# A change to a kernel

A Trainium2 kernel in Tile. Each change is traced through the code before it is run; then its result is given, and at the end why.

## The inputs

From the reference program:

~~~python
D_MODEL = 1024
BATCH = 1
SEQ = 1024
DEPTH = 1
DEC_BATCH = 8
DEC_SEQ = 1
PAST_LEN = 8192
PAGE_SIZE = 128
SSM_WIDTH = D_MODEL // 2
SSM_GROUP = 16
SSM_GROUPS = SSM_WIDTH // SSM_GROUP
SSM_STATE = 64
SGU_WIDTH = D_MODEL // 2
SGU_CHUNK = 128
SGU_HEADS = 4
SGU_HEAD_DIM = SGU_WIDTH // SGU_HEADS
D_FF = 4 * D_MODEL
PLE_DIM = 256
IN_COLS = SSM_WIDTH + 2 * SGU_WIDTH + 2 * D_MODEL
DN_ALPHA = float((2 * DEPTH) ** 0.25)
DN_BETA = float((8 * DEPTH) ** -0.25)
LN_EPS = 1e-5
kernel_name = "s5_gmlp_gated_hybrid_step"
_first_inputs = setup_inputs
_narrow_inputs = setup_inputs
~~~

The reference program's inputs, by name, type and shape:

~~~text
x_prompt: float32 [1, 1024, 1024]
x_sample: float32 [8, 1, 1024]
state_ssm_re: float32 [1, 8, 32, 64]
state_ssm_im: float32 [1, 8, 32, 64]
p_prompt: float32 [1, 1, 1024, 256]
p_sample: float32 [1, 8, 1, 256]
w_in: float32 [1, 1024, 3584]
b_in: float32 [1, 3584]
ssm_lambda_re: float32 [1, 32, 64]
ssm_lambda_im: float32 [1, 32, 64]
ssm_log_dt: float32 [1, 32]
ssm_b_re: float32 [1, 32, 64, 16]
ssm_b_im: float32 [1, 32, 64, 16]
ssm_c_re: float32 [1, 32, 16, 64]
ssm_c_im: float32 [1, 32, 16, 64]
ssm_d: float32 [1, 512]
w_glu: float32 [1, 512, 512]
b_glu: float32 [1, 512]
sgu_ln_g: float32 [1, 512]
sgu_ln_b: float32 [1, 512]
sgu_w: float32 [1, 4, 128, 128]
sgu_b: float32 [1, 4, 128]
w_branch_a: float32 [1, 512, 1024]
w_branch_b: float32 [1, 512, 1024]
w_out: float32 [1, 1024, 1024]
b_out: float32 [1, 1024]
ln1_g: float32 [1, 1024]
ln1_b: float32 [1, 1024]
w_up: float32 [1, 1024, 4096]
b_up: float32 [1, 4096]
w_down: float32 [1, 4096, 1024]
b_down: float32 [1, 1024]
w_ple: float32 [1, 256, 1024]
w_ple_gate: float32 [1, 1024, 1024]
b_ple_gate: float32 [1, 1024]
ln2_g: float32 [1, 1024]
ln2_b: float32 [1, 1024]
~~~

## The kernel

This version passes the check below. Parts that the changes do not touch are left out, as marked.

~~~python
from contextlib import ExitStack
import math
import numpy as np
import concourse.bass as bass
import concourse.tile as tile
from concourse import mybir
from concourse._compat import with_exitstack
F32 = mybir.dt.float32
F32R = mybir.dt.float32r
I32 = mybir.dt.int32
AF = mybir.ActivationFunctionType
ALU = mybir.AluOpType
PSUM = bass.MemoryType.PSUM
DRAM = bass.MemoryType.DRAM
D = 1024
SEQ = 1024
NS = 8
NTOK = SEQ + NS
NT = 3
TT = NTOK // NT
KD = D // 128
DFF = 4096
FB = DFF // 128
G = 32
ALPHA = float(2.0 ** 0.25)
# ... lines 26 to 31 stand in the diff
def _layout():
    n = 0
    for name, w in (
        ("b_ua", 4), ("b_ub", 4), ("b_v", 4), ("b_ga", 8), ("b_gb", 8), ("b_glu", 4), ("b_out", 8),
        ("ln1_g", 8), ("ln1_b", 8), ("b_up", FB), ("b_down", 8), ("b_pg", 8),
        ("ln2_g", 8), ("ln2_b", 8), ("lam_re", 16), ("lam_im", 16), ("log_dt", 16),
        ("ssm_d", 16), ("w00", 4), ("sb0", 4),
    ):
        _COLS[name] = (n, w)
        n += w
    return n
NVEC = _layout()
@with_exitstack
def hybrid_step_kernel(ctx: ExitStack, tc: tile.TileContext, i, o):
    nc = tc.nc
    V = nc.vector
    S = nc.scalar
# ... lines 49 to 60 stand in the diff
        return p.tile([128, NTOK] if shape is None else shape, dt, tag=tag, name=name or tag)
    def stt(eng, out, in0, sc, in1, op0, op1):
        eng.scalar_tensor_tensor(out=out, in0=in0, scalar=sc, in1=in1, op0=op0, op1=op1)
    def tt(eng, out, a, b, op):
        eng.tensor_tensor(out=out, in0=a, in1=b, op=op)
    def ts(eng, out, a, s1, s2, op0, op1):
        eng.tensor_scalar(out=out, in0=a, scalar1=s1, scalar2=s2, op0=op0, op1=op1)
    def ts1(eng, out, a, s1, op0):
        eng.tensor_scalar(out=out, in0=a, scalar1=s1, scalar2=None, op0=op0)
    vec = cpool.tile([128, NVEC], F32, tag="vec", name="vec")
    ident = cpool.tile([128, 128], F32, tag="ident", name="ident")
    ones = cpool.tile([128, 128], F32, tag="ones", name="ones")
    def col(name, j=0):
        n, _ = _COLS[name]
        return vec[:, n + j:n + j + 1]
    def cols(name):
        n, w = _COLS[name]
        return vec[:, n:n + w]
    def split(hi, lo, src, hi_eng="act"):
        if hi_eng == "act":
            S.activation(out=hi, in_=src, func=AF.Copy)
        else:
            V.tensor_copy(out=hi, in_=src)
        tt(V, lo, src, hi.bitcast(F32), ALU.subtract)
    def wsl(w, j):
        return (w[:, 0, j * 128:(j + 1) * 128], w[:, 1, j * 128:(j + 1) * 128])
    def mm3(out, ws, xs, t0, n, start=True, stop=True):
        last = len(ws) - 1
        for k in range(len(ws)):
            wh, wl = ws[k]
            xh, xl = xs[k]
            sl = slice(t0, t0 + n)
            T.matmul(out, wh, xh[:, sl], start=(start and k == 0), stop=False)
            T.matmul(out, wh, xl[:, sl], start=False, stop=False)
            T.matmul(out, wl, xh[:, sl], start=False, stop=(stop and k == last))
    def big():
        return psb.tile([128, 3, 512], F32, tag="big", name="big")
    def fv(ps):
        return ps[:, :, 0:TT]
    def f3(u):
        return u.rearrange("p (t n) -> p t n", t=NT)
    def mm_full(ws, xs, t0=0, n=NT):
        ps = big()
        last = len(ws) - 1
        for k in range(len(ws)):
            wh, wl = ws[k]
            ah, al = xs[k]
            for w_, x_, st_, sp_ in ((wh, ah, k == 0, False), (wh, al, False, False),
                                     (wl, ah, False, k == last)):
                for t in range(t0, t0 + n):
                    T.matmul(ps[:, t, 0:TT], w_, x_[:, t * TT:(t + 1) * TT], start=st_, stop=sp_)
        return ps
    class Stream:
        SPL, RAW = 3, 6
        def __init__(self):
            self.src, self.raw, self.tiles = [], {}, {}
            self.nd = self.ns = 0
        def dma(self, upto):
            while self.nd < len(self.src) and self.nd <= upto:
                raw = rawp.tile([128, 1024], F32, tag="raw", name="raw")
                nc.sync.dma_start(out=raw, in_=self.src[self.nd])
                self.raw[self.nd] = raw
                self.nd += 1
        def split(self, upto):
            while self.ns < len(self.src) and self.ns <= upto:
                self.dma(self.ns)
                w = hlp.tile([128, 2, 1024], F32R, tag="hl", name="hl")
                split(w[:, 0, :], w[:, 1, :], self.raw.pop(self.ns))
                self.tiles[self.ns] = w
                self.ns += 1
                self.dma(min(self.ns - 1 + 3, upto + 3))
        def get(self, idx):
            self.split(idx + self.SPL)
            return self.tiles.pop(idx)
    st = Stream()
    names = []
    def reg(name, ap):
        names.append(name)
        st.src.append(ap)
    for m in range(4):
        reg(("ua", m), i["w_ua"][m])
    for m in range(16):
        reg(("gate", m), i["w_gate"][m])
    for m in range(4):
        reg(("v", m), i["w_v"][m])
    for m in range(4):
        reg(("ub", m), i["w_ub"][m])
    for m in range(2):
        reg(("glu", m), i["w_glu"][m])
    for m in range(8):
        reg(("pab", m), i["w_pab"][m])
# ... lines 152 to 175 stand in the diff
    ud = [dram.tile([128, NTOK], F32, tag=f"ud{k}", name=f"ud{k}") for k in range(4)]
    yd = [dram.tile([128, NTOK], F32, tag=f"yd{k}", name=f"yd{k}") for k in range(4)]
    kp = [dram.tile([16, 8, 240], F32, tag=f"kp{k}", name=f"kp{k}") for k in range(4)]
    gd = [dram.tile([128, NTOK], F32, tag=f"gd{k}", name=f"gd{k}") for k in range(16)]
    xh = [unit(f"A{k}", F32R, name=f"xh{k}") for k in range(KD)]
    xl = [unit(f"A{8 + k}", F32R, name=f"xl{k}") for k in range(KD)]
    xs = list(zip(xh, xl))
    ssm_ctx = ExitStack()
    sp = ssm_ctx.enter_context(tc.tile_pool(name="ssm", bufs=1))
    sp2 = ssm_ctx.enter_context(tc.tile_pool(name="ssm2", bufs=2))
    xtags = ["O", "T", "M", "Y", "O", "T", "L", "Sst"]
    xn = [0]
    xraw = {}
    def dma_x(t, k0, n):
        tg = xtags[xn[0] % 8]
        raw = (sp2 if tg in "OT" else sp).tile([128, n, TT], F32, tag=tg, name="xraw")
        xn[0] += 1
        nc.sync.dma_start(out=raw, in_=i["xT"][k0:k0 + n, :, t * TT:(t + 1) * TT].rearrange("k p n -> p k n"))
        xraw[t, k0] = raw
    def split_x(t, k0, n):
        sl = slice(t * TT, (t + 1) * TT)
        for j in range(n):
            k = k0 + j
            split(xh[k][:, sl], xl[k][:, sl], xraw[t, k0][:, j, :], "act" if k % 2 else "dve")
    V.memset(ones, 1.0 / D)
    wps = pss.tile([128, 512], F32, tag="sm", name="wps")
    for _ in range(11):
        T.matmul(wps[:, 0:128], ones, ones, start=True, stop=True)
    w0 = rawp.tile([128, 1024], F32, tag="raw", name="raw")
    h0_ = hlp.tile([128, 2, 1024], F32R, tag="hl", name="hl")
    for k in range(2):
        c = slice(k * 512, (k + 1) * 512)
        dma_x(0, k, 1)
        nc.sync.dma_start(out=w0[:, c], in_=i["w_ua"][0][:, c])
    for k in range(2):
        c = slice(k * 512, (k + 1) * 512)
        V.tensor_copy(out=xh[k][:, 0:TT], in_=xraw[0, k][:, 0, :])
        S.activation(out=h0_[:, 0, c], in_=w0[:, c], func=AF.Copy)
        tt(V, xl[k][:, 0:TT], xraw[0, k][:, 0, :], xh[k][:, 0:TT].bitcast(F32), ALU.subtract)
        tt(V, h0_[:, 1, c], w0[:, c], h0_[:, 0, c].bitcast(F32), ALU.subtract)
    st.tiles[0] = h0_
# ... lines 217 to 232 left out
    def uw_sl(m, k):
        c0 = (k % 2) * 512 + m * 128
# ... lines 235 to 239 left out
    cur = [None, 3]
# ... lines 241 to 246 left out
        S.activation(out=ubuf[m][:, t * TT:(t + 1) * TT], in_=r, func=AF.Identity, bias=col("b_ua", m))
    def ua_kouter(t):
        sl = slice(t * TT, (t + 1) * TT)
        rr = [region(t, m) for m in range(4)]
        for k in range(KD):
            for m in range(4):
                wh, wl = uw_sl(m, k)
# ... lines 254 to 264 left out
    for m in range(4):
        r_ = region(1, m)
        mm3(r_, [uw_sl(m, k) for k in range(KD)], xs, TT, TT)
# ... lines 268 to 278 left out
    def sm(shape=(128, 16), dt=F32, tag=None):
        cnt[0] += 1
        return sp.tile(list(shape), dt, tag=tag or f"s{cnt[0]}", name=f"s{cnt[0]}")
# ... lines 282 to 302 left out
        V.tensor_copy(out=ki, in_=k)
# ... lines 304 to 357 left out
    V.reciprocal(out=den, in_=den)
# ... lines 359 to 398 left out
    V.tensor_copy(out=er[:, 1, :], in_=pwr[:, 8, :])
    V.tensor_copy(out=ei[:, 1, :], in_=pwi[:, 8, :])
# ... lines 401 to 408 left out
    def setup_dve(q):
# ... lines 410 to 412 left out
        for g2 in range(2):
            pr = slice(64 * g2, 64 * g2 + 64)
# ... lines 415 to 447 left out
        for ri, src in enumerate((car, nai)):
# ... lines 449 to 453 left out
        ps = pss.tile([128, 512], F32, tag="sm", name="kps")
# ... lines 455 to 460 left out
        S.activation(out=kz[:, :, 1:8, :], in_=psv[:, :, 1:8, :], func=AF.Copy)
# ... lines 462 to 468 left out
        Tt = sp2.tile([128, 8, 128], F32, tag="T", name="Tt")
# ... lines 470 to 476 left out
            ps = pss.tile([128, 512], F32, tag="sm", name="tps")
# ... lines 478 to 481 left out
    def load_u(q):
        U = sp2.tile([128, 8, UC], F32, tag="U", name="U")
        Uq[q] = U
        src = ud[q].rearrange("(g c) x -> c g x", g=8)
# ... lines 486 to 497 left out
    def ssm_S(q):
# ... lines 499 to 501 left out
        done = 0
        for n in (3, 3, 2):
            ps = pss.tile([128, 512], F32, tag="sm", name="sps")
# ... lines 505 to 539 left out
        V.tensor_copy(out=cr_[:, 0, :], in_=er[:, 8, :])
        V.tensor_copy(out=cr_[:, 1, :], in_=ei[:, 8, :])
# ... lines 542 to 552 left out
        V.tensor_copy(out=C[:, :, :, 1:17], in_=Lv[:, :, :, :, 7])
# ... lines 554 to 558 left out
        V.tensor_copy(out=outst[:, :, g8], in_=C[:, :, :, 16])
# ... lines 560 to 591 left out
    def ssm_y(q):
        Hst = stS[q // 2]
        Y = sp.tile([128, 8, HC], F32, tag="Y", name="Y")
        done = 0
        for n in (3, 3, 2):
            ps = pss.tile([128, 512], F32, tag="sm", name="yps")
# ... lines 598 to 605 left out
        dst = yd[q].rearrange("(g c) x -> c g x", g=8)
# ... lines 607 to 612 left out
    for mp in range(2):
# ... lines 614 to 622 left out
    def gate_tile(m, t):
        if t == 0:
            gps[m] = (W("gate", m), big())
        w, ps = gps[m]
        mm3(ps[:, t, 0:TT], [wsl(w, k) for k in range(KD)], xs, t * TT, TT)
        if t == NT - 1:
            sg = unit(f"T{m % 2}", name="sg")
            S.activation(out=f3(sg), in_=fv(ps), func=AF.Sigmoid,
                         bias=col("b_ga" if m < 8 else "b_gb", m % 8))
# ... lines 632 to 668 left out
    for slot in range(48):
# ... lines 670 to 674 left out
    pools["B"] = ctx.enter_context(tc.tile_pool(name="unitsB", bufs=1))
# ... lines 676 to 685 left out
    RS_K = -0.375 * C1 ** 5
    def rsqrt_(y, x, a, b):
        yi = y.bitcast(I32)
        V.tensor_scalar(out=yi, in0=x.bitcast(I32), scalar1=1, scalar2=None,
                        op0=ALU.logical_shift_right)
        ts(V, yi, yi, -1.0, 1595932665.0, ALU.mult, ALU.add)
        tt(V, a, y, y, ALU.mult)
        tt(V, b, a, x, ALU.mult)
        stt(V, y, b, -2.38924456, y, ALU.add, ALU.mult)
        tt(V, a, y, y, ALU.mult)
        tt(V, b, a, x, ALU.mult)
        stt(V, a, b, -RS_A, b, ALU.add, ALU.mult)
        stt(V, y, a, RS_B, y, ALU.add, ALU.mult)
# ... lines 699 to 708 left out
    def y_in(m):
        r_ = unit(f"T{m % 2}", name="yr")
        nc.sync.dma_start(out=r_, in_=yd[m])
        S.activation(out=yt[m][:, 0:SEQ].rearrange("p (n s j) -> p s n j", s=8, n=8),
                     in_=r_[:, 0:SEQ].rearrange("p (s n j) -> p s n j", s=8, n=8),
                     func=AF.Gelu_apprx_tanh)
        S.activation(out=yt[m][:, SEQ:NTOK], in_=r_[:, SEQ:NTOK], func=AF.Gelu_apprx_tanh)
# ... lines 716 to 718 left out
        ps = mm_full([wsl(w, k) for k in range(KD)], xs)
        u = unit(f"B{m}", name=f"vf{m}")
        S.activation(out=f3(u), in_=fv(ps), func=AF.Gelu_apprx_tanh, bias=col("b_v", m))
# ... lines 722 to 729 left out
        ps = pss.tile([128, 512], F32, tag="sm", name="vps")
# ... lines 731 to 733 left out
        S.activation(out=v, in_=ps[0:np_, :], func=AF.Copy)
        V.bn_stats(out=vst[0:np_, n, :], in_=v)
        V.bn_aggr(out=vmv[0:np_, n, :], in_=vst[0:np_, n, :])
# ... lines 737 to 755 left out
        ps = big()
# ... lines 757 to 773 left out
        ps = big()
# ... lines 775 to 793 left out
        S.activation(out=f3(ubt[m]), in_=fv(ps), func=AF.Gelu_apprx_tanh, bias=col("b_ub", m))
# ... lines 795 to 807 left out
    for m in range(4):
        if m % 2 == 0:
            w = W("glu", m // 2)
        ps = mm_full([wsl(w, 4 * (m % 2) + k) for k in range(4)], yhl)
        sg = unit(f"T{m % 2}", name="sg")
        S.activation(out=f3(sg), in_=fv(ps), func=AF.Sigmoid, bias=col("b_glu", m))
# ... lines 814 to 821 left out
    mg = []
# ... lines 823 to 843 left out
    def ln_steps(src, t0, n, total, tmpu, gname, bname, fin):
        sl = slice(t0, t0 + n)
        y = total[:, sl]
        a, b, x = (tmpu[:, k * TT:k * TT + n] for k in range(3))
        pm = pss.tile([128, 512], F32, tag="sm", name="mps")
        mean = pm[:, 0:n]
        T.matmul(mean, ones, total[:, sl], start=True, stop=True)
        for m in range(8):
            tt(V, src[m][:, sl], src[m][:, sl], mean, ALU.subtract)
            part, eng = ((y, P), (x, V))[m % 2]
            if m < 2:
                S.activation(out=part, in_=src[m][:, sl], func=AF.Square)
            else:
                sq = (a, b)[m % 2]
                S.activation(out=sq, in_=src[m][:, sl], func=AF.Square)
                tt(eng, part, part, sq, ALU.add)
            if m % 4 == 3:
                yield
        yield
        pv = pss.tile([128, 512], F32, tag="sm", name="vps")
        var = pv[:, 0:n]
        T.matmul(var, ones, y, start=True, stop=False)
        T.matmul(var, ones, x, start=False, stop=True)
        yield
        ts1(V, x, var, EPS, ALU.add)
        rsqrt_(y, x, a, b)
        yield
        for m in range(8):
            s_ = src[m][:, sl]
            stt(V, s_, s_, col(gname, m), y, ALU.mult, ALU.mult)
            S.activation(out=s_, in_=s_, func=AF.Identity, scale=RS_K, bias=col(bname, m))
            if fin is not None:
                fin(m, sl)
            if m % 4 == 3:
                yield
    def ln_last(src, t0, n, total, tmpu, gname, bname, fin, step_):
        sl = slice(t0, t0 + n)
        xs_ = [s_[:, sl] for s_ in src]
        a, b, x = (tmpu[:, k * TT:k * TT + n] for k in range(3))
        d2, dl = (tmpv[:, k * TT:k * TT + n] for k in range(2))
        y, ssq = total[:, sl], tmpv[:, 2 * TT:2 * TT + n]
        q4, q5, q6 = (tmpw[:, k * TT:k * TT + n] for k in range(3))
        if step_ < 7:
            if step_ == 4:
                pm = pss.tile([128, 512], F32, tag="sm", name="mps")
                T.matmul(pm[:, 0:n], ones5, y, start=True, stop=True)
                V.tensor_copy(out=dl, in_=pm[:, 0:n])
            for m in (range(5) if step_ == 4 else (step_,)):
                tt(V, xs_[m], xs_[m], dl, ALU.subtract)
                sq = (ssq, a, b, a, q4, q5, q6)[m]
                S.activation(out=sq, in_=xs_[m], func=AF.Square)
                if 0 < m < 4:
                    tt(P, ssq, ssq, sq, ALU.add)
                elif m > 4:
                    tt(V, q4, q4, sq, ALU.add)
            return
        pm = pss.tile([128, 512], F32, tag="sm", name="mps")
        pv = pss.tile([128, 512], F32, tag="sm", name="vps")
        tt(V, xs_[7], xs_[7], dl, ALU.subtract)
        S.activation(out=b, in_=xs_[7], func=AF.Square)
        for m in (5, 6):
            T.matmul(pm[:, 0:n], ones, xs_[m], start=(m == 5), stop=False)
        for k, sq in enumerate((ssq, q4)):
            T.matmul(pv[:, 0:n], ones, sq, start=(k == 0), stop=False)
        T.matmul(pm[:, 0:n], ones, xs_[7], start=False, stop=True)
        T.matmul(pv[:, 0:n], ones, b, start=False, stop=True)
        S.activation(out=d2, in_=pm[:, 0:n], func=AF.Square)
        S.activation(out=dl, in_=pm[:, 0:n], func=AF.Copy)
        stt(V, x, pv[:, 0:n], EPS, d2, ALU.add, ALU.subtract)
        for m in range(8):
            tt(P, xs_[m], xs_[m], dl, ALU.subtract)
        rsqrt_(y, x, a, b)
        for m in range(8):
            stt(V, xs_[m], xs_[m], col(gname, m), y, ALU.mult, ALU.mult)
            if m in (7,):
                ts(V, xs_[m], xs_[m], RS_K, col(bname, m), ALU.mult, ALU.add)
            else:
                S.activation(out=xs_[m], in_=xs_[m], func=AF.Identity, scale=RS_K, bias=col(bname, m))
            fin(m, sl)
    class Queue:
        def __init__(self):
            self.q = []
        def add(self, gen):
            self.q.append(gen)
        def pull(self, n=1):
            while n and self.q:
                try:
                    next(self.q[0])
                    n -= 1
                except StopIteration:
                    self.q.pop(0)
# ... lines 935 to 1109 stand in the diff
    def kslices(w, nm):
        k, n = w.shape
        return np.ascontiguousarray(
            w.reshape(k // 128, 128, n // 128, 128).transpose(2, 1, 0, 3)).reshape(n // 128, 128, k)
    def colv(v):
        return v.reshape(-1, 128).T
    d = {}
    def order(x):
        return x.reshape(8, 16, CH, -1).transpose(0, 2, 1, 3).reshape(SEQ, -1)
    xp = order(A["x_prompt"][0])
    X = np.concatenate([xp, A["x_sample"][:, 0, :]], axis=0)
    d["xT"] = np.ascontiguousarray(X.T).reshape(KD, 128, NTOK)
    pp = order(A["p_prompt"][0, 0])
    PP = np.concatenate([pp, A["p_sample"][0, :, 0, :]], axis=0)
    d["pT"] = np.ascontiguousarray(PP.T).reshape(2, 128, NTOK)
    w_in = A["w_in"][0]
    d["w_ua"] = w_in[:, 0:512].reshape(4, 2, 128, 512).transpose(0, 2, 1, 3).reshape(4, 128, 1024)
    d["w_ub"] = kslices(w_in[:, 512:1024], 4)
    d["w_v"] = kslices(w_in[:, 1024:1536], 4)
    d["w_gate"] = kslices(w_in[:, 1536:3584], 16)
    d["w_glu"] = kslices(A["w_glu"][0], 4).reshape(2, 2, 128, 512).transpose(0, 2, 1, 3).reshape(2, 128, 1024)
# ... lines 1131 to 1142 stand in the diff
    vec = np.zeros((128, NVEC), f)
    def put(name, v, rows=128):
        n, w = _COLS[name]
        vec[:rows, n:n + w] = v
    put("b_ua", colv(b_in[0:512]))
    put("b_ub", colv(b_in[512:1024]))
    put("b_v", colv(b_in[1024:1536]))
    put("b_ga", colv(b_in[1536:2560]))
    put("b_gb", colv(b_in[2560:3584]))
    put("b_glu", colv(A["b_glu"][0]))
    for n in ("b_out", "ln1_g", "ln1_b", "b_up", "b_down", "ln2_g", "ln2_b"):
        put(n, colv(A[n][0]))
    put("b_pg", colv(A["b_ple_gate"][0]))
    put("lam_re", sep(A["ssm_lambda_re"][0]))
    put("lam_im", sep(A["ssm_lambda_im"][0]))
    put("log_dt", sep(np.repeat(A["ssm_log_dt"][0][:, None], 64, axis=1)))
    put("ssm_d", A["ssm_d"][0].reshape(16, 2, 16).transpose(1, 2, 0).reshape(32, 16), 32)
    put("w00", A["sgu_w"][0][:, 0, 0][None, :])
    put("sb0", A["sgu_b"][0][:, 0][None, :])
    d["vec"] = vec
    def sepb(x):
        return x.reshape(16, 2, 64, 16).transpose(1, 2, 0, 3).reshape(128, 16, 16)
# ... lines 1165 to 1167 left out
    def seph(x):
        return x.reshape(NS, 16, 2, 64).transpose(2, 3, 1, 0).reshape(128, 16, NS)
# ... lines 1170 to 1172 left out
    perm = np.arange(128).reshape(16, 8).T.reshape(128)
    sb = A["sgu_b"][0][:, perm].reshape(512)
    bc = np.concatenate([A["sgu_ln_g"][0], A["sgu_ln_b"][0], sb])
    d["bcv"] = np.repeat(bc[None, :], 128, axis=0)
    wt = A["sgu_w"][0][:, perm][:, :, perm].transpose(2, 0, 1).reshape(128, 512)
    mask = np.tril(np.ones((128, 128), f))[perm][:, perm].T
    d["sgu_w"] = np.concatenate([wt, mask], axis=1)
    return {k: np.ascontiguousarray(v, dtype=f) for k, v in d.items()}
_OUTS = {"o_y": (KD, 128, NTOK), "o_state": (128, 2, 16), "o_sstate": (128, 2, 16, NS), "o_v": (NS, 512)}
# ... lines 1182 to 1201 left out
~~~

## The check

Each version is built for the chip and then run in the instruction-level simulator with its race detector on. The run must end, and the outputs must be finite and agree with the reference within bounds. A version can fail by a data race, a semaphore race, a deadlock, NaN or inf, wrong values, a read of memory that it has not written, or a refusal by the build. The simulator fills memory that was never written with NaN and refuses most reads of bytes that still belong to an earlier tile. Tile gives a tile its slot at its first write; tiles of one tag take their slots in the order in which the code first writes them, while other ready work may be reordered; a deadlock over slots is found when the kernel is built. The race detector takes semaphore waits and drains, with what follows from them, as order. Queue order serves between TensorE's matmuls and transposes, except in the row-tile case below; on another engine it does not order a compute instruction's write after an earlier compute instruction's read, whatever the distance. It also counts as data races, when nothing orders them, two engines on one PSUM bank and 32-partition quadrant, reads included; two matmuls from different row tiles of one tiling mode into one bank and quadrant; and two Pool instructions in which different Q7 cores both read or both write the same 16 partitions, the cores being counted from each operand's start partition. A wait on an engine's compute instruction covers its earlier compute instructions. Most reads of SBUF or PSUM bytes last written under another tensor's name are refused, padding included.

## Change 1, to the kernel above

~~~diff
--- before.py
+++ after.py
@@ -26,6 +26,8 @@
 EPS = 1e-5
 CH = 8
 NCH = SEQ // CH
+HF = NTOK // 2
+QT = HF // 2
 UC = NCH + 2 * NS
 HC = NCH + NS
 _COLS = {}
@@ -49,12 +51,13 @@
     P = nc.gpsimd
     T = nc.tensor
     cpool = ctx.enter_context(tc.tile_pool(name="const", bufs=1))
-    rawp = ctx.enter_context(tc.tile_pool(name="raw", bufs=3))
+    rawp = ctx.enter_context(tc.tile_pool(name="raw", bufs=4))
     hlp = ctx.enter_context(tc.tile_pool(name="hl", bufs=4))
     dram = ctx.enter_context(tc.tile_pool(name="dram", bufs=1, space=DRAM))
     ua_pool = ctx.enter_context(tc.tile_pool(name="unitsA", bufs=1))
     pss = ctx.enter_context(tc.tile_pool(name="pss", bufs=2, space=PSUM))
-    psb = ctx.enter_context(tc.tile_pool(name="psb", bufs=2, space=PSUM))
+    psb_ctx = ExitStack()
+    psb = psb_ctx.enter_context(tc.tile_pool(name="psb", bufs=2, space=PSUM))
     pools = {"A": ua_pool}
     def unit(tag, dt=F32, shape=None, name=None):
         p = pools["B"] if tag[0] == "B" else pools["A"]
@@ -152,24 +155,13 @@
     for p_ in range(2):
         for m in range(8):
             reg(("out", p_, m), i["w_out"][m])
-    for m in range(2):
-        reg(("ple", m), i["w_ple"][m])
-    for p_ in range(2):
-        for m in range(8):
-            reg(("pg", p_, m), i["w_pg"][m])
-    NG = FB // 4
-    for f in range(4):
-        reg(("up", f), i["w_up"][f])
-    for g in range(NG - 2):
-        reg(("up", 4 * g + 4), i["w_up"][4 * g + 4])
-        for mp in range(4):
-            reg(("down", g, mp), i["w_down"][g * 4 + mp])
-        for j in range(1, 4):
-            reg(("up", 4 * g + 4 + j), i["w_up"][4 * g + 4 + j])
-    for f in range(28, 32):
-        reg(("up", f), i["w_up"][f])
-    for m in range(4):
-        reg(("dl", m), i["w_dl"][m])
+    for m in range(8):
+        reg(("pg", 0, m), i["w_pg"][m])
+    PGO = (0, 4, 1, 5, 2, 6, 3, 7)
+    for j, m in enumerate(PGO):
+        if j % 4 == 0:
+            reg(("ple", j // 4), i["w_ple"][j // 4])
+        reg(("pg", 1, m), i["w_pg"][m])
     order = {n: k for k, n in enumerate(names)}
     def W(*name):
         return st.get(order[name])
@@ -935,175 +927,460 @@
         def drain(self):
             self.pull(1 << 30)
     lnq = Queue()
+    psb_ctx.close()
+    psq = ctx.enter_context(tc.tile_pool(name="psq", bufs=3, space=PSUM))
+    def region2():
+        return psq.tile([128, 2, 512], F32, tag="q", name="q")
+    def rv(ps):
+        return ps[:, :, 0:QT]
+    def h2(u):
+        return u.rearrange("p (j n) -> p j n", j=2)
+    def mm_half(ps, ws, xs_, start=True, stop=True):
+        last = len(ws) - 1
+        for k in range(len(ws)):
+            wh, wl = ws[k]
+            ah, al = xs_[k]
+            for w_, x_, st_, sp_ in ((wh, ah, start and k == 0, False), (wh, al, False, False),
+                                     (wl, ah, False, stop and k == last)):
+                for j in range(2):
+                    T.matmul(ps[:, j, 0:QT], w_, x_[:, j * QT:(j + 1) * QT], start=st_, stop=sp_,
+                             skip_group_check=True)
     pre = [unit(f"A{m}", name=f"pre{m}") for m in range(8)]
     ssum = unit("T0", name="ssum")
     tmpu = unit("T1", name="lnt")
     xtag = ["B12", "B17", "B18", "B19"]
     xrs = {}
     passes = [(p_, m) for p_ in range(2) for m in range(8)]
-    tiles = {0: (0, 1), 1: (1, 2)}
-    def mm_pass(ws, xs_, t0, n):
-        if n > 1:
-            return mm_full(ws, xs_, t0, n)[:, t0:t0 + n, 0:TT]
-        r_ = big()[:, 0, 0:TT]
-        mm3(r_, ws, xs_, t0 * TT, TT)
-        return r_.unsqueeze(1)
+    half = lambda p_: slice(p_ * HF, (p_ + 1) * HF)
+    quarter = lambda j: slice(j * QT, (j + 1) * QT)
     def load_xr(j):
         if j < len(passes):
             p_, m = passes[j]
-            t0, n = tiles[p_]
             xr = unit(xtag[j % 4], name="xr")
-            nc.sync.dma_start(out=xr[:, 0:n * TT], in_=i["xT"][m][:, t0 * TT:(t0 + n) * TT])
+            nc.sync.dma_start(out=xr[:, 0:HF], in_=i["xT"][m][:, half(p_)])
             xrs[j] = xr
+    b1tags = {(0, m): t_ for m, t_ in enumerate(
+        ["A12", "A13", "A14", "A15", "B8", "B9", "B10", "B11"])}
+    b1tags.update({(1, m): t_ for m, t_ in enumerate(
+        ["A8", "A9", "A10", "A11", "B0", "B1", "B2", "B3"])})
+    xb = {}
+    def x1_split(m, sl):
+        p_ = sl.start // HF
+        if (p_, m) not in xb:
+            xb[p_, m] = unit(b1tags[p_, m], F32R, [128, 2, HF], name=f"xb{p_}_{m}")
+        o_ = slice(sl.start - p_ * HF, sl.stop - p_ * HF)
+        u = xb[p_, m]
+        split(u[:, 0, o_], u[:, 1, o_], pre[m][:, sl], "act" if m % 2 else "dve")
+    def xops(tiles):
+        return [(u[:, 0, :], u[:, 1, :]) for u in tiles]
     load_xr(0)
     load_xr(1)
     for j, (p_, m) in enumerate(passes):
         w = W("out", p_, m)
         load_xr(j + 2)
-        t0, n = tiles[p_]
-        sl = slice(t0 * TT, (t0 + n) * TT)
-        xr = xrs.pop(j)[:, 0:n * TT]
+        sl = half(p_)
+        xr = xrs.pop(j)[:, 0:HF]
         S.activation(out=xr, in_=xr, func=AF.Identity, scale=ALPHA, bias=col("b_out", m))
-        ps = mm_pass([wsl(w, k) for k in range(KD)], mg, t0, n)
-        v3 = lambda u: u.rearrange("p (t n) -> p t n", n=TT)
-        tt(V, v3(pre[m][:, sl]), ps, v3(xr), ALU.add)
+        ps = region2()
+        mm_half(ps, [wsl(w, k) for k in range(KD)], [(a[:, sl], b[:, sl]) for a, b in mg])
+        tt(V, h2(pre[m][:, sl]), rv(ps), h2(xr), ALU.add)
         if m == 1:
             tt(P, ssum[:, sl], pre[0][:, sl], pre[1][:, sl], ALU.add)
         elif m > 1:
             tt(P if m < 7 else V, ssum[:, sl], ssum[:, sl], pre[m][:, sl], ALU.add)
         if p_ == 0 and m == 7:
-            lnq.add(ln_steps(pre, 0, TT, ssum, tmpu, "ln1_g", "ln1_b", None))
-            cur[1] = 3
+            for q in range(2):
+                lnq.add(ln_steps(pre, q * QT, QT, ssum, tmpu, "ln1_g", "ln1_b", x1_split))
         if p_ == 1:
-            lnq.pull(1)
+            lnq.pull(2)
+    lnq.drain()
+    for q in range(2, 4):
+        lnq.add(ln_steps(pre, q * QT, QT, ssum, tmpu, "ln1_g", "ln1_b", x1_split))
+    acctags = ["B4", "B5", "B6", "B7", "B13", "B14", "B15", "B16"]
     ph = []
     for k in range(2):
-        praw = unit(f"B{8 + k}", name=f"praw{k}")
+        praw = unit(acctags[6 + k], name=f"praw{k}")
         nc.sync.dma_start(out=praw, in_=i["pT"][k])
-        a, b = unit(f"A{12 + k}", F32R, name=f"ph{k}"), unit(f"A{14 + k}", F32R, name=f"pl{k}")
+        a, b = unit(xtag[2 * k], F32R, name=f"ph{k}"), unit(xtag[2 * k + 1], F32R, name=f"pl{k}")
         split(a, b, praw)
         ph.append((a, b))
-    x1tags = ["B0", "B1", "B2", "B3", "B4", "B5", "B6", "B7", "A8", "A9", "A10", "A11",
-              "B13", "B14", "B15", "B16"]
-    x1hl = [(unit(x1tags[2 * m], F32R, name=f"x1h{m}"), unit(x1tags[2 * m + 1], F32R, name=f"x1l{m}"))
-            for m in range(8)]
-    acctags = ["B10", "B11", "B8", "B9", "B12", "B17", "B18", "B19"]
     acc = [unit(acctags[m], name=f"acc{m}") for m in range(8)]
+    accd = [dram.tile([128, NTOK], F32, tag=f"accd{m}", name=f"accd{m}") for m in range(8)]
+    def pg(p_, m):
+        w = W("pg", p_, m)
+        ps = region2()
+        mm_half(ps, [wsl(w, k) for k in range(KD)], xops([xb[p_, k] for k in range(KD)]))
+        S.activation(out=h2(acc[m][:, half(p_)]), in_=rv(ps), func=AF.Sigmoid, bias=col("b_pg", m))
+    for m in range(8):
+        pg(0, m)
+        lnq.pull(3)
     lnq.drain()
-    def x1_split(m, sl):
-        split(x1hl[m][0][:, sl], x1hl[m][1][:, sl], pre[m][:, sl], "act" if m % 2 else "dve")
+    ttags = [["T0", "T1", "B4", "B13"], ["A0", "A4", "B5", "B14"], ["A1", "A5", "B6", "B15"],
+             ["A2", "A6", "B7", "B16"]]
+    acctags = ["B4", "B5", "B6", "B7", "B13", "B14", "B15", "B16"]
+    xq = {n: [None] * 4 for n in ("11", "21", "22", "T1", "T2", "T3", "T4")}
+    for k in range(4):
+        xq["11"][k], xq["21"][k], xq["22"][k] = xb[0, k], xb[0, k + 4], xb[1, k + 4]
+    def x1_comb(k):
+        b11, b12 = pre[k][:, half(0)], pre[k][:, half(1)]
+        b21, b22 = pre[k + 4][:, half(0)], pre[k + 4][:, half(1)]
+        tt(V, b11, b12, b11, ALU.subtract)
+        tt(V, b12, b22, b12, ALU.subtract)
+        tt(V, b22, b22, b11, ALU.subtract)
+        tt(V, b21, b21, b22, ALU.subtract)
+        for n, src, tg in zip(("T1", "T2", "T3", "T4"), (b11, b22, b12, b21), ttags[k]):
+            u = unit(tg, F32R, [128, 2, HF], name=f"x{n}_{k}")
+            split(u[:, 0, :], u[:, 1, :], src, "act" if n in ("T1", "T3") else "dve")
+            xq[n][k] = u
+    for j, m in enumerate(PGO):
+        if j % 4 == 0:
+            wp = W("ple", j // 4)
+        pg(1, m)
+        for p_ in range(2):
+            ps = region2()
+            mm_half(ps, [wsl(wp, 2 * (j % 4) + k) for k in range(2)],
+                    [(a[:, half(p_)], b[:, half(p_)]) for a, b in ph])
+            tt(V, h2(acc[m][:, half(p_)]), h2(acc[m][:, half(p_)]), rv(ps), ALU.mult)
+        stt(V, acc[m], pre[m], ALPHA, acc[m], ALU.mult, ALU.add)
+        nc.sync.dma_start(out=accd[m], in_=acc[m])
+        if j % 2:
+            x1_comb(m - 4)
+    PROD = {"P1": "11", "P2": "21", "P3": "22", "P4": "T4", "P5": "T1", "P6": "T2", "P7": "T3"}
+    hd = [dram.tile([7, 2, 128, HF], F32, tag=f"hd{k}", name=f"hd{k}") for k in range(8)]
+    HD = {"11": 0, "21": 1, "22": 2, "T1": 3, "T3": 4, "T2": 5, "T4": 6}
+    C5 = slice(0, 512)
+    D5 = slice(512, 1024)
+    UPO = [("P1", 0, C5), ("P5", 0, D5), ("P6", 1, C5), ("P3", 1, D5), ("P7", 2, C5), ("P2", 2, D5),
+           ("P4", 3, D5)]
+    NP = FB // 2
+    wq = {}
+    done = [0]
+    def raw_():
+        return rawp.tile([128, 1024], F32, tag="raw", name="raw")
+    def hl_():
+        return hlp.tile([128, 2, 1024], F32R, tag="hl", name="hl")
+    upr = {}
+    def up_prep(n):
+        p, t = n // 4, n % 4
+        if t == 0:
+            ra, rb, rc, rd = (raw_() for _ in range(4))
+            upr[p] = (ra, rb, rc, rd)
+            nc.sync.dma_start(out=ra[:, C5], in_=i["w_up"][p][:, C5])
+            nc.sync.dma_start(out=rd, in_=i["w_up"][p + NP])
+            nc.sync.dma_start(out=rc[:, D5], in_=i["w_up"][p][:, D5])
+        ra, rb, rc, rd = upr[p]
+        if t == 0:
+            tt(V, ra[:, D5], rd[:, C5], rd[:, D5], ALU.add)
+        elif t == 1:
+            tt(V, rb[:, C5], ra[:, D5], ra[:, C5], ALU.subtract)
+            tt(V, rb[:, D5], rc[:, D5], rb[:, C5], ALU.subtract)
+        elif t == 2:
+            tt(V, rc[:, C5], ra[:, C5], rd[:, C5], ALU.subtract)
+        w = hl_()
+        c = D5 if t == 3 else slice(0, 1024)
+        split(w[:, 0, c], w[:, 1, c], (ra, rb, rc, rd)[t][:, c])
+        wq[n] = w
+    def up_ahead(n):
+        while done[0] < 4 * NP and done[0] <= n:
+            up_prep(done[0])
+            done[0] += 1
+    free = ["A3", "A7"] + [b1tags[1, k] for k in range(4)] + xtag
+    ptags, htags = free[0:2], (free[2:6], free[6:10])
+    def up_pair(p):
+        tg = htags[p % 2]
+        hA, hB, tA, tB = (unit(tg[k], F32, [128, 2, HF], name=nm)
+                          for k, nm in enumerate(("hA", "hB", "tA", "tB")))
+        pu = unit(ptags[0], F32, [128, 2, HF], name="pu")
+        p5 = unit(ptags[1], F32, [128, 2, HF], name="p5")[:, 0]
+        p1s, u2s = pu[:, 0], pu[:, 1]
+        b1, b2 = col("b_up", p), col("b_up", p + NP)
+        a, c, b = region2(), region2(), region2()
+        ps = {"P1": a, "P6": a, "P7": a, "P4": a, "P5": c, "P3": c, "P2": b}
+        for nm, t, cs_ in UPO:
+            up_ahead(4 * p + t + 3)
+            w = wq[4 * p + t]
+            c0 = cs_.start
+            mm_half(ps[nm], [(w[:, 0, c0 + 128 * k:c0 + 128 * k + 128],
+                              w[:, 1, c0 + 128 * k:c0 + 128 * k + 128]) for k in range(4)],
+                    xops(xq[PROD[nm]]), start=nm in ("P1", "P5", "P2"))
+            r_ = rv(ps[nm])
+            if nm == "P1":
+                S.activation(out=h2(p1s), in_=r_, func=AF.Copy)
+            elif nm == "P5":
+                S.activation(out=h2(p5), in_=r_, func=AF.Copy)
+            elif nm == "P6":
+                S.activation(out=h2(u2s), in_=r_, func=AF.Copy)
+            elif nm == "P3":
+                stt(V, h2(hA[:, 1]), r_, b1, h2(u2s), ALU.add, ALU.add)
+            elif nm == "P7":
+                stt(V, h2(hB[:, 1]), r_, b2, h2(p5), ALU.add, ALU.add)
+            elif nm == "P2":
+                stt(V, h2(hA[:, 0]), r_, b1, h2(p1s), ALU.add, ALU.add)
+                stt(V, hA, hA, 0.0, hA, ALU.max, ALU.mult)
+            else:
+                S.activation(out=h2(hB[:, 0]), in_=r_, func=AF.Identity, bias=b2)
+                stt(V, hB, hB, 0.0, hB, ALU.max, ALU.mult)
+        for k in range(4):
+            wq.pop(4 * p + k)
+        d_ = hd[p // 2]
+        put = lambda q, n, src: nc.gpsimd.dma_start(
+            out=d_[q:q + n, p % 2].rearrange("q p n -> p q n"), in_=src)
+        tt(P, tA[:, 0], hA[:, 1], hA[:, 0], ALU.subtract)
+        put(0, 1, hA[:, 0:1])
+        tt(P, tA[:, 1], hB[:, 1], hA[:, 1], ALU.subtract)
+        tt(P, tB[:, 0], hB[:, 1], tA[:, 0], ALU.subtract)
+        put(3, 2, tA)
+        tt(P, tB[:, 1], hB[:, 0], tB[:, 0], ALU.subtract)
+        put(1, 2, hB)
+        put(5, 2, tB)
+    for p in range(NP):
+        up_pair(p)
+    DNO = ["P1", "P2", "P6", "P7", "P4", "P5", "P3"]
+    s1d = [dram.tile([128, 1024], F32, tag=f"s1d{k}", name=f"s1d{k}") for k in range(8)]
+    s2d = [dram.tile([128, 1024], F32, tag=f"s2d{k}", name=f"s2d{k}") for k in range(8)]
+    pools_free = [f"A{k}" for k in range(16)] + ["T0", "T1"] + [f"B{k}" for k in range(20)]
+    acc2tags = ["A3", "A7"] + [b1tags[1, k] for k in range(4)] + ["B12", "B17"]
+    rest = [t_ for t_ in pools_free if t_ not in acc2tags]
+    utags, rtags, xrtags, ntags = rest[0:2], rest[2:5], rest[5:8], rest[8:]
+    NH = len(ntags)
+    acc = []
     for m in range(8):
-        x1_split(m, slice(0, TT))
-    for t in (1, 2):
-        lnq.add(ln_steps(pre, t * TT, TT, ssum, tmpu, "ln1_g", "ln1_b", x1_split))
-    for m in range(8):
-        if m % 4 == 0:
-            w = W("ple", m // 4)
-        ps = mm_full([wsl(w, 2 * (m % 4) + k) for k in range(2)], ph)
-        S.activation(out=f3(acc[m]), in_=fv(ps), func=AF.Copy)
-        lnq.pull(1)
-    for j, (p_, m) in enumerate(passes):
-        w = W("pg", p_, m)
-        t0, n = tiles[p_]
-        if p_ == 1 and m == 0:
-            lnq.drain()
-        ps = mm_pass([wsl(w, k) for k in range(KD)], x1hl, t0, n)
-        sl = slice(t0 * TT, (t0 + n) * TT)
-        sg = unit("A12" if m % 2 else "A13", name="sg")
-        S.activation(out=f3(sg)[:, t0:t0 + n, :], in_=ps, func=AF.Sigmoid, bias=col("b_pg", m))
-        tt(V, acc[m][:, sl], acc[m][:, sl], sg[:, sl], ALU.mult)
-        S.activation(out=pre[m][:, sl], in_=pre[m][:, sl], func=AF.Identity, scale=ALPHA,
-                     bias=col("b_down", m))
-        tt(V, acc[m][:, sl], acc[m][:, sl], pre[m][:, sl], ALU.add)
-        if p_ == 0:
-            lnq.pull(1)
-    htags = [(f"A{2 * j}", f"A{2 * j + 1}") for j in range(4)] + [("A12", "A13"), ("A14", "A15")]
-    hs = {}
-    def up(f, defer=False):
-        w = W("up", f)
-        ps = mm_full([wsl(w, k) for k in range(KD)], x1hl)
-        r_ = unit("T0" if f % 2 else "T1", name="relu")
-        S.activation(out=f3(r_), in_=fv(ps), func=AF.Relu, bias=col("b_up", f))
-        tt(V, r_, r_, r_, ALU.mult)
-        if defer:
+        u = unit(acc2tags[m], name=f"acb{m}")
+        nc.sync.dma_start(out=u, in_=accd[m])
+        acc.append(u)
+    us = [unit(utags[k], F32, [128, 2, HF], name=f"us{k}") for k in range(2)]
+    usl = [us[m // 2][:, m % 2] for m in range(4)]
+    wn = [0]
+    wdn = {}
+    xrn = [0]
+    def xraw_():
+        xrn[0] += 1
+        return unit(xrtags[xrn[0] % 3], F32, [128, 1024], name="rawx")
+    def dn_src(m, j, kh):
+        return i["w_dn"][m][:, j * 2048 + kh * 1024:j * 2048 + kh * 1024 + 1024]
+    def dn_raw(pr, mp, kh):
+        def ld(src, extra=False):
+            r_ = xraw_() if extra else raw_()
+            nc.sync.dma_start(out=r_, in_=src)
             return r_
-        up_split(f, r_, htags[f % 6])
-    def up_split(f, r_, tags):
-        a, b = unit(tags[0], F32R, name="hh"), unit(tags[1], F32R, name="hl_")
-        split(a, b, r_)
-        hs[f] = (a, b)
-    def down(g):
-        for m in range(8):
-            if m % 2 == 0:
-                w = W("down", g, m // 2)
-            ps = mm_full([wsl(w, 4 * (m % 2) + k) for k in range(4)], [hs[4 * g + k] for k in range(4)])
-            tt(V, f3(acc[m]), f3(acc[m]), fv(ps), ALU.add)
-    for f in range(4):
-        up(f)
-    for g in range(NG - 2):
-        up(4 * g + 4)
-        down(g)
-        for j in range(1, 4):
-            up(4 * g + 4 + j)
-    up(28)
-    up(29)
-    late = [(f, up(f, True)) for f in (30, 31)]
-    for (f, r_), tags in zip(late, (("B0", "B1"), ("B2", "B3"))):
-        up_split(f, r_, tags)
-    sum2 = unit("B13", name="sum2")
-    tmp2 = unit("B14", name="lnt2")
-    tmpv = unit("B15", name="lnt3")
-    tmpw = unit("T0", name="lnt4")
-    ones5 = unit("B16", shape=[128, 128], name="ones5")
-    V.memset(ones5, 1.0 / 640.0)
-    sum_ = lambda m, sl, eng: tt(eng, sum2[:, sl], acc[0][:, sl] if m == 1 else sum2[:, sl],
-                                 acc[m][:, sl], ALU.add)
-    wd = {}
-    for m in range(4):
-        w = W("dl", m)
-        wd[m] = (w[:, 0, :], w[:, 1, :])
-    for m, tags in zip(range(4, 8), (("B4", "B5"), ("B6", "B7"), ("A8", "A9"), ("A10", "A11"))):
-        raw = rawp.tile([128, 1024], F32, tag="raw", name="rawd")
-        nc.sync.dma_start(out=raw, in_=i["w_dl"][m])
-        a, b = unit(tags[0], F32R, name="dh"), unit(tags[1], F32R, name="dl")
-        split(a[:, 0:1024], b[:, 0:1024], raw)
-        wd[m] = (a, b)
-    hk = [hs[24 + k] for k in range(8)]
-    LT = NTOK // 4
-    def dmm(r_, m, t0, ks):
-        for k in ks:
-            c = slice(k * 128, (k + 1) * 128)
-            wh, wl = wd[m][0][:, c], wd[m][1][:, c]
-            xh_, xl_ = hk[k][0][:, t0:t0 + LT], hk[k][1][:, t0:t0 + LT]
-            T.matmul(r_, wh, xh_, start=(k == 0), stop=False)
-            T.matmul(r_, wh, xl_, start=False, stop=False)
-            T.matmul(r_, wl, xh_, start=False, stop=(k == 7))
+        if pr == "P1":
+            return ld(dn_src(mp, 0, kh))
+        if pr == "P2":
+            return ld(dn_src(mp, 1, kh))
+        if pr == "P4":
+            return ld(dn_src(mp + 4, 1, kh))
+        if pr == "P5":
+            return ld(s1d[2 * mp + kh])
+        if pr == "P6":
+            r1 = ld(dn_src(mp + 4, 0, kh), True)
+            r2 = ld(dn_src(mp + 4, 1, kh))
+            r3 = ld(dn_src(mp, 0, kh), True)
+            tt(V, r1, r1, r2, ALU.add)
+            nc.sync.dma_start(out=s1d[2 * mp + kh], in_=r1)
+            tt(V, r2, r1, r3, ALU.subtract)
+            nc.sync.dma_start(out=s2d[2 * mp + kh], in_=r2)
+            return r2
+        if pr == "P7":
+            r1 = ld(dn_src(mp, 0, kh))
+            r2 = ld(dn_src(mp + 4, 0, kh), True)
+        else:
+            r1 = ld(dn_src(mp, 1, kh))
+            r2 = ld(s2d[2 * mp + kh], True)
+        tt(V, r1, r1, r2, ALU.subtract)
+        return r1
+    seq = [(pr, mp, kh) for pr in DNO for mp in range(4) for kh in range(2)]
+    def dn_ahead(n, last=len(seq)):
+        while wn[0] < last and wn[0] <= n:
+            r_ = dn_raw(*seq[wn[0]])
+            w = hl_()
+            split(w[:, 0, :], w[:, 1, :], r_)
+            wdn[wn[0]] = (w[:, 0, :], w[:, 1, :])
+            wn[0] += 1
+    hn = [0]
+    hraw = {}
+    hop = {}
+    def h_load(n):
+        if n >= 56 or n in hraw:
+            return
+        r_ = unit(rtags[n % 3], F32, [128, 2, HF], name="hraw")
+        nc.sync.dma_start(out=r_, in_=hd[n % 8][HD[PROD[DNO[n // 8]]]].rearrange("s p n -> p s n"))
+        hraw[n] = r_
+    def h_prep(n):
+        if n >= 112:
+            return
+        h_load(n // 2)
+        u = unit(ntags[n % NH], F32R, [128, 2, HF], name="hop")
+        src = hraw[n // 2][:, n % 2]
+        if n % 4 == 3:
+            V.tensor_copy(out=u[:, 0, :], in_=src)
+        else:
+            S.activation(out=u[:, 0, :], in_=src, func=AF.Copy)
+        tt(P if n % 3 == 2 else V, u[:, 1, :], src, u[:, 0, :].bitcast(F32), ALU.subtract)
+        hop[n] = (u[:, 0, :], u[:, 1, :])
+        if n % 2:
+            hraw.pop(n // 2)
+            h_load(n // 2 + 1)
+            h_load(n // 2 + 2)
+    def h_ahead(n):
+        while hn[0] <= min(n, 111):
+            h_prep(hn[0])
+            hn[0] += 1
+    sum2 = unit("T1", name="sum2") if "T1" in utags else None
+    LT = QT
+    lt = {}
     def ln2_out(m, sl):
         (nc.scalar if m in (5, 7) else nc.sync).dma_start(out=o["o_y"][m][:, sl], in_=acc[m][:, sl])
-    for t in range(4):
-        t0 = t * LT
-        sl = slice(t0, t0 + LT)
-        rg = {}
-        if t == 0:
-            for m in range(4):
-                rg[m] = (big()[:, 0, 0:LT] if m < 2 else
-                         pss.tile([128, 512], F32, tag="sm", name="one")[:, 0:LT])
-                dmm(rg[m], m, t0, range(6))
+    def kmm(r_, w, x_, st_, sp_):
+        wh, wl = w
+        xh_, xl_ = x_
+        T.matmul(r_, wh, xh_, start=st_, stop=False, skip_group_check=True)
+        T.matmul(r_, wh, xl_, start=False, stop=False, skip_group_check=True)
+        T.matmul(r_, wl, xh_, start=False, stop=sp_, skip_group_check=True)
+    def dn_unit(pi, mp):
+        pr = DNO[pi]
+        ps = region2()
+        for k in range(16):
+            n = (pi * 4 + mp) * 2 + k // 8
+            if k % 8 == 0:
+                dn_ahead(n + 3, 48)
+            w = wdn[n]
+            c = slice((k % 8) * 128, (k % 8) * 128 + 128)
+            wk = (w[0][:, c], w[1][:, c])
+            xk = hop[16 * pi + k]
+            for w_, x_, st_, sp_ in ((wk[0], xk[0], k == 0, False), (wk[0], xk[1], False, False),
+                                     (wk[1], xk[0], False, k == 15)):
+                for j in range(2):
+                    T.matmul(ps[:, j, 0:QT], w_, x_[:, quarter(j)], start=st_, stop=sp_,
+                             skip_group_check=True)
+            if mp == 3:
+                hop.pop(16 * pi + k)
+                h_ahead(16 * pi + k + NH)
+            if k % 8 == 7:
+                wdn.pop(n)
+        r_ = rv(ps)
+        A1, A2 = acc[mp], acc[mp + 4]
+        q1, q2 = half(0), half(1)
+        b1, b2 = col("b_down", mp), col("b_down", mp + 4)
+        u = usl[mp]
+        add = lambda dst: tt(V, h2(dst), h2(dst), r_, ALU.add)
+        if pr == "P1":
+            S.activation(out=h2(u), in_=r_, func=AF.Copy)
+            stt(V, h2(A1[:, q1]), r_, b1, h2(A1[:, q1]), ALU.add, ALU.add)
+        elif pr == "P2":
+            add(A1[:, q1])
+        elif pr == "P6":
+            add(u)
+            stt(V, A1[:, q2], u, b1, A1[:, q2], ALU.add, ALU.add)
+        elif pr == "P7":
+            add(u)
+            stt(V, A2[:, q1], u, b2, A2[:, q1], ALU.add, ALU.add)
+            stt(V, A2[:, q2], u, b2, A2[:, q2], ALU.add, ALU.add)
+        elif pr == "P4":
+            add(A2[:, q1])
+        elif pr == "P5":
+            add(A2[:, q2])
+            add(A1[:, q2])
+    h_ahead(NH - 1)
+    def sum_(ms, sl, first):
+        for k, m in enumerate(ms):
+            if first and k == 0:
+                continue
+            tt(P, sum2[:, sl], acc[ms[0]][:, sl] if first and k == 1 else sum2[:, sl],
+               acc[m][:, sl], ALU.add)
+    perm = [4, 5, 6, 7, 0, 1, 2, 3]
+    accp = [acc[m] for m in perm]
+    def ln_last(t0, n, step_):
+        sl = slice(t0, t0 + n)
+        xs_ = [s_[:, sl] for s_ in accp]
+        a, b, x = (tmp2[:, k * TT:k * TT + n] for k in range(3))
+        d2, dl = (tmpv[:, k * TT:k * TT + n] for k in range(2))
+        y, ssq = sum2[:, sl], tmpv[:, 2 * TT:2 * TT + n]
+        q4, q5, q6 = (tmpw[:, k * TT:k * TT + n] for k in range(3))
+        if step_ < 7:
+            if step_ == 4:
+                pm = pss.tile([128, 512], F32, tag="sm", name="mps")
+                T.matmul(pm[:, 0:n], ones5, y, start=True, stop=True)
+                V.tensor_copy(out=dl, in_=pm[:, 0:n])
+            for m in (range(5) if step_ == 4 else (step_,)):
+                tt(V, xs_[m], xs_[m], dl, ALU.subtract)
+                sq = (ssq, a, b, a, q4, q5, q6)[m]
+                S.activation(out=sq, in_=xs_[m], func=AF.Square)
+                if 0 < m < 4:
+                    tt(P, ssq, ssq, sq, ALU.add)
+                elif m > 4:
+                    tt(V, q4, q4, sq, ALU.add)
+            return
+        pm = pss.tile([128, 512], F32, tag="sm", name="mps")
+        pv = pss.tile([128, 512], F32, tag="sm", name="vps")
+        tt(V, xs_[7], xs_[7], dl, ALU.subtract)
+        S.activation(out=b, in_=xs_[7], func=AF.Square)
+        for m in (5, 6):
+            T.matmul(pm[:, 0:n], ones, xs_[m], start=(m == 5), stop=False)
+        for k, sq in enumerate((ssq, q4)):
+            T.matmul(pv[:, 0:n], ones, sq, start=(k == 0), stop=False)
+        T.matmul(pm[:, 0:n], ones, xs_[7], start=False, stop=True)
+        T.matmul(pv[:, 0:n], ones, b, start=False, stop=True)
+        S.activation(out=d2, in_=pm[:, 0:n], func=AF.Square)
+        S.activation(out=dl, in_=pm[:, 0:n], func=AF.Copy)
+        stt(V, x, pv[:, 0:n], EPS, d2, ALU.add, ALU.subtract)
         for m in range(8):
-            if m in rg:
-                dmm(rg[m], m, t0, (6, 7))
+            tt(P, xs_[m], xs_[m], dl, ALU.subtract)
+        rsqrt_(y, x, a, b)
+        for m in range(8):
+            stt(V, xs_[m], xs_[m], col("ln2_g", perm[m]), y, ALU.mult, ALU.mult)
+            if m in (7,):
+                ts(V, xs_[m], xs_[m], RS_K, col("ln2_b", perm[m]), ALU.mult, ALU.add)
             else:
-                rg[m] = big()[:, 0, 0:LT]
-                dmm(rg[m], m, t0, range(8))
-            tt(V, acc[m][:, sl], acc[m][:, sl], rg[m], ALU.add)
-            if 0 < m < (8 if t < 3 else 5):
-                sum_(m, sl, P if m < (7 if t < 3 else 4) else V)
-            lnq.pull(1)
-            if t == 3 and m >= 4:
-                ln_last(acc, t0, LT, sum2, tmp2, "ln2_g", "ln2_b", ln2_out, m)
-        lnq.drain()
-        if t < 3:
-            lnq.add(ln_steps(acc, t0, LT, sum2, tmp2, "ln2_g", "ln2_b", ln2_out))
+                S.activation(out=xs_[m], in_=xs_[m], func=AF.Identity, scale=RS_K,
+                             bias=col("ln2_b", perm[m]))
+            ln2_out(perm[m], sl)
+    for pi in range(5):
+        for mp in range(4):
+            dn_unit(pi, mp)
+    spare = [ntags[n % NH] for n in range(112, 112 + NH - 16)]
+    sum2 = unit(utags[0], name="sum2")
+    tmp2 = unit(utags[1], name="lnt2")
+    for q in range(2):
+        sum_(list(range(8)), quarter(q), True)
+        lnq.add(ln_steps(acc, q * QT, QT, sum2, tmp2, "ln2_g", "ln2_b", ln2_out))
+    for mp in range(4):
+        dn_unit(5, mp)
+        lnq.pull(5)
+    lnq.drain()
+    otags = [ntags[n % NH] for n in range(80, 96)]
+    tmpv = unit(rtags[0], name="lnt3")
+    tmpw = unit(rtags[1], name="lnt4")
+    ones5 = unit(rtags[2], shape=[128, 128], name="ones5")
+    V.memset(ones5, 1.0 / 640.0)
+    dn_ahead(51)
+    for n in range(52, 56):
+        r_ = dn_raw(*seq[n])
+        a, b = (unit(otags[2 * (n - 52) + k], F32R, [128, 1024], name="dh") for k in range(2))
+        split(a, b, r_)
+        wdn[n] = (a, b)
+    for q in range(2, 4):
+        sl = quarter(q)
+        sum_([4, 5, 6, 7], sl, True)
+        for mp in range(4):
+            r_ = region2()[:, 0, 0:QT]
+            for k in range(16):
+                w = wdn[48 + 2 * mp + k // 8]
+                c = slice((k % 8) * 128, (k % 8) * 128 + 128)
+                x_ = hop[96 + k]
+                kmm(r_, (w[0][:, c], w[1][:, c]),
+                    (x_[0][:, quarter(q - 2)], x_[1][:, quarter(q - 2)]), k == 0, k == 15)
+            tt(V, acc[mp][:, sl], acc[mp][:, sl], r_, ALU.add)
+            if q == 2:
+                sum_([mp], sl, False)
+                if mp == 3:
+                    lnq.add(ln_steps(acc, q * QT, QT, sum2, tmp2, "ln2_g", "ln2_b", ln2_out))
+            else:
+                lnq.pull(5)
+                if mp == 3:
+                    lnq.drain()
+                if mp == 0:
+                    tt(V, sum2[:, sl], sum2[:, sl], acc[0][:, sl], ALU.add)
+                ln_last(q * QT, QT, 4 + mp)
 def _prepare(a):
     f = np.float32
     A = {k: np.asarray(v) for k, v in a.items()}
@@ -1131,12 +1408,11 @@
     pa, pb = kslices(A["w_branch_a"][0], 8), kslices(A["w_branch_b"][0], 8)
     d["w_pab"] = np.concatenate([pa, pb], axis=2)
     d["w_out"] = kslices(A["w_out"][0], 8)
-    d["w_ple"] = kslices(A["w_ple"][0], 8).reshape(2, 4, 128, 256).transpose(0, 2, 1, 3).reshape(2, 128, 1024)
+    d["w_ple"] = kslices(A["w_ple"][0], 8)[[0, 4, 1, 5, 2, 6, 3, 7]].reshape(
+        2, 4, 128, 256).transpose(0, 2, 1, 3).reshape(2, 128, 1024)
     d["w_pg"] = kslices(A["w_ple_gate"][0], 8)
     d["w_up"] = kslices(A["w_up"][0], FB)
-    wd = A["w_down"][0].reshape(8, 4, 128, 4, 2, 128)
-    d["w_down"] = wd[:6].transpose(0, 3, 2, 4, 1, 5).reshape(24, 128, 1024)
-    d["w_dl"] = kslices(A["w_down"][0][3072:], 8)
+    d["w_dn"] = kslices(A["w_down"][0], 8)
     b_in = A["b_in"][0]
     def sep(x):
         return x.reshape(16, 2, 64).transpose(1, 2, 0).reshape(128, 16)
~~~

### Trace

1. Hunks in diff order.
 - Constants: HF = 1032/2 = 516 and QT = 258.
 - Pools: `raw` goes from 3 to 4 slots. `psb` moves into its own stack.
 - Stream: only ua to out, then pg 0, then ple and pg 1 in `PGO` order.
 - Main hunk: `psq` has 3 slots of 2 banks. The out passes run on token halves, then pg and ple, then `x1_comb`, then seven-product up (`up_pair`) through DRAM `hd`, then seven-product down (`dn_unit`) with tags dealt from `rest`, then a last product by quarters with `otags` and LN2.
 - `_prepare`: `w_ple` is permuted and `w_dn` replaces `w_down` and `w_dl`.

2. PSUM. `pss` takes 2 banks and `psb` 2×3. After `psb_ctx.close()`, `psq` takes 3×2, so the total is 8 again. Does anything call `big()` after the close? The new code uses `region2()` and `pss` only. A 258-column fp32 output lies inside one bank. Closed.

3. SBUF. Units: 38 tags × 4128 = 156864 bytes. `hl` is 4×8192 = 32768 and `raw` 4×4096 = 16384. The printed constants are vec 768 + 512 + 512 = 1792. The sum is 207808 against about 212,800, leaving about 5,000 for tiles in left-out lines. During the SSM phase the sum cannot be formed. No printed line overflows.

4. Out passes. In pass 1 `lnq.pull(2)` runs `x1_split`, which writes `xb[0,m]` in A12-A15 and B8-B11 while `mg` is still read. Are those tags held by `mg`? The lines that make `mg` are left out, so this is not settled. `ln_steps` yields 7 times; two generators need 14 steps, and 8×2 pulls cover them. `sl.start // HF` gives 0, 0, 1, 1 for starts 0, 258, 516, 774. Good.

5. Stream with `wp` held. `wp` is tile s and is read until j%4 == 3, while pg tiles s+1 to s+4 are fetched. Four `hl` slots hold s to s+3; tile s+4 can take the slot of s+1 once its pg matmuls end, and nothing in those needs s+4. Slots come from a free pool, so this closes.

6. `x1_comb`. After four in-place subtractions: b11 = T1, b12 = B22−B12 = T3, b22 = B22−T1 = T2, b21 = B21−T2 = −T4. The zip matches names and sources. At j=1, m=4, k=0: tags T0, T1 (ssum and tmpu, drained) and B4, B13 (acc 0 and 4, already sent to `accd`). k=1 takes A0 and A4 (pre 0 and 4, finished) with B5 and B14. k=3 takes A2, A6, B7, B16. Each old tile has its last reader earlier in the code.

7. Up. `ra` = [A11|S1], `rb` = [S2|S4], `rc` = [S3|A12], and `rd` right half = A22. `UPO` picks matching halves. Region `a` collects P1, P6, P7 and −A22·T4; `c` collects P5, P3; `b` holds P2. Only P1, P5 and P2 start a group, so the later ones add by the written bits, as the Trainium skill's PSUM page describes for a matmul without `first_mm`. hA[:,1] = P5+P3+b1+U2 = C12, and hB[:,1] = U3+b2+P5 = C22. Right. For `hl`: `up_ahead(4p+t+3)` at t=1 asks for tile 4p+4, after the last read of tile 4p (P5). Closed.

8. `hd`. `put(3, 2, tA)` stores T1 and T3 at 3 and 4; `put(5, 2, tB)` stores T2 and T4 at 5 and 6; `put(1, 2, hB)` stores C21 and C22 at 1 and 2. `HD` agrees, and every index 0 to 6 is written before `h_load`.

9. Down weights: S1 and S2 go to `s1d` and `s2d` in P6, before P5 and P3 load them. The `dn_unit` sums give U2 and U3 in `u` and put each product where it belongs. `dn_ahead(n + 3, 48)` keeps four `hl` tiles, with the slot of n−1 free. Closed.

10. Tags in down. `pools_free` has 16+2+20 = 38 names. `acc2tags` removes 8, leaving 30. `utags` = A0, A1; `rtags` = A2, A4, A5; `xrtags` = A6, A12, A13; `ntags` is 22 names, so NH = 22. Operand n lives in `ntags[n % 22]`, one slot each, since the unit pools have `bufs=1`.

11. Refill. At mp == 3, `hop.pop(16 * pi + k)` is followed by `h_ahead(16 * pi + k + NH)`. At pi=0, k=0 this prepares operand 22 in tag 0, whose operand 0 has just been read last. At pi=4, k=15 it reaches 64+15+22 = 101. At pi=5, k=0 it prepares 102 in tag 102 % 22 = 14, where operand 80 was; at k=9 it prepares 111 in tag 1. Fine inside this loop.

12. State before the last product: live operands are 96 to 111, in tag indices 8 to 21, 0 and 1. Free indices are 2 to 7. `spare`, taken over n = 112 to 117, names exactly 2 to 7, but no later line reads `spare`.

13. `otags = [ntags[n % NH] for n in range(80, 96)]` gives indices 14 to 21, then 0 to 7. Is it safe because operands 80 to 95 are finished? They are, but step 11 put 102 to 111 into indices 14 to 21, 0 and 1. The loop `for n in range(52, 56)` takes `otags[0]` to `otags[7]`, indices 14 to 21, which hold live operands 102 to 109.

14. Follow one. `unit(otags[0])` for n=52 is first written by `split(a, b, r_)`, so it needs the slot of hop[102]. That slot is released only after all its readers, `x_ = hop[96 + k]` at k=6 for mp 0 to 3 in both quarters. At mp=2 those matmuls use `wdn[48 + 4 + k // 8]`; k=6 gives `wdn[52]`, the tile waiting for the slot. The write waits for the reader and the reader for the write. Could another slot serve? The tag has one. Could reordering help? No order of ready work removes the circle.

15. Remaining places. `sum2` and `tmp2` take A0 and A1 after P7, the last use of `us`. `tmpv`, `tmpw` and `ones5` take the `rtags` after the last `hraw`. `dn_ahead(51)` fills the four `hl` slots with 48 to 51. All sound.

16. Weighing. The arithmetic holds. The unseen `mg` tags and the unformed SBUF sum are only possibilities. The circle on eight unit tags is certain on every schedule and is met when slots are assigned at build. The forecast is a deadlock over slots, before any value is computed.

Verdict before the run: it deadlocks (chance of passing: 3 in 100).

### Result

The version deadlocked.

~~~text
DeadlockException: Deadlock detected!
Tile dh_13855 (needed by I-13857, InstActivation from kernel.py::84) is waiting for a slot of tag 'B10' of pool 'unitsB' (bufs=1); all of that tag's slots are held by hop_13686.
Tile dh_13864 (needed by I-13866, InstActivation from kernel.py::84) is waiting for a slot of tag 'B13' of pool 'unitsB' (bufs=1); all of that tag's slots are held by hop_13706.
Tile dh_13873 (needed by I-13875, InstActivation from kernel.py::84) is waiting for a slot of tag 'B15' of pool 'unitsB' (bufs=1); all of that tag's slots are held by hop_13726.
Tile dh_13882 (needed by I-13884, InstActivation from kernel.py::84) is waiting for a slot of tag 'B18' of pool 'unitsB' (bufs=1); all of that tag's slots are held by hop_13746.
If the tiles on a line above must be live at the same time, raise bufs= for their tag or give some of them another tag.
  line 1474, in kernel: with tile.TileContext(nc) as tc:
~~~

## Trying a fix

Steps 13 and 14 found this. `B10`, `B13`, `B15` and `B18` are `ntags` indices 14, 16, 18 and 20, where `hop` 102, 104, 106 and 108 live. Eight free tags are needed: `spare` supplies six, and `xrtags[0:2]` two after their last `rawx`.

~~~diff
--- before.py
+++ after.py
@@ -1348,5 +1348,5 @@
         lnq.pull(5)
     lnq.drain()
-    otags = [ntags[n % NH] for n in range(80, 96)]
+    otags = spare + xrtags[0:2]
     tmpv = unit(rtags[0], name="lnt3")
     tmpw = unit(rtags[1], name="lnt4")
~~~

`spare` holds indices 2 to 7, whose operands 90 to 95 end in P6's successor P5. The last pair, A6 and A12, goes to n=55; by count their last `rawx` tiles belong to n=53 and n=54, and n=55's is in A13. No writer then waits for its own reader, and sizes stay within 4128 bytes per tag. The quarter loop and LN2 tail, like all values, have not yet been run, so a hidden race or wrong value remains the risk. Chance of passing: 85 in 100.

The patched version passed the check.

The run confirms that the slots now close and the values hold; the patched version was not run on a chip. The patch cures the fault for the check by using tags that are free or soon freed. It adds no needless order, and gives up no part of the change. "P6's successor P5" is false: in `DNO` P7 follows P6. Operands 90 to 95 do end in P5.

## Why change 1 failed

By the message and the pools' `bufs=1`, a tag with one slot serves a new tile only after the old tile's last reader. No reader of the old tile may need the new one, directly or through work that must come before that reader.

Before the change, the late `dh` and `dl` tiles took B4 to B7 and A8 to A11, tags of `x1hl`. Its last readers, the matmuls of `up(31)`, used no down weight. The operands still live, `hs` 24 to 31, lay under other tags.

On a chip. The build stops while the instructions are being ordered, so no program exists and nothing reaches a chip.

The trace in hindsight. Steps 11 to 14 decided it: the refill at distance 22, the live set, and the reader that needs the waiting tile. The message lists four of the eight tags in step 16. The other four belong to the second tile of each trip.

Step 4 left the tags of `mg` open because those lines are left out, and step 3 could not form the sum for the SSM phase. The patched version keeps both, so in the simulator neither is a fault. The failing version never ran the arithmetic of steps 6 to 9. The patched version runs those products unchanged and passes.

To carry over. When tiles late in a kernel borrow tags from a rotation with one slot per tag, recompute which tiles hold those tags after the last prefetch. Then check whether a reader of such a tile also needs the borrowed one, directly or through work that must come before that reader.
